# A change to a kernel

A Trainium2 kernel in raw Bass. Each change is traced through the code before it is run; then its result is given, and at the end why.

## The inputs

From the reference program:

~~~python
D_MODEL = 1024
BATCH = 1
SEQ = 512
DEPTH = 1
POOL_WINDOWS = (2, 4, 8, 16)
POOL_GROUPS = len(POOL_WINDOWS)
POOL_GROUP_W = 128
POOL_W = POOL_GROUPS * POOL_GROUP_W
N_HEADS = 8
HEAD_DIM = 64
N_KV_GROUPS = 2
HEADS_PER_GROUP = N_HEADS // N_KV_GROUPS
ATTN_W = N_HEADS * HEAD_DIM
KV_W = N_KV_GROUPS * HEAD_DIM
N_KV_SLOTS = 6
N_NSA_BRANCHES = 3
CMP_BLOCK = 32
CMP_STRIDE = 16
CMP_HIDDEN = 128
SEL_BLOCK = 64
N_SELECT = 16
WINDOW = 512
QUERY_CHUNK = 16
ROPE_THETA = 500000.0
ROT_DIM = HEAD_DIM // 4
N_MERGE = 2
D_FF = 2816
CONV_WIDTH = 3
IN_W = POOL_W + ATTN_W + N_KV_SLOTS * KV_W + N_HEADS * N_NSA_BRANCHES + N_MERGE * D_MODEL
RMS_EPS = 1e-6
NEG_INF = -1e30
SEL_FORCE = 1e9
DEPTH_2 = 2
MIX_WIDTH = D_MODEL
CONV_A_WIDTH = MIX_WIDTH // 4
DIFF_WIDTH = MIX_WIDTH // 2
CONF_WIDTH = MIX_WIDTH - CONV_A_WIDTH - DIFF_WIDTH
N_DIFF_HEADS = 4
DIFF_HEAD_DIM = DIFF_WIDTH // (2 * N_DIFF_HEADS)
DIFF_V_DIM = 2 * DIFF_HEAD_DIM
SHORT_CONV_K = 3
CONF_CONV_K = 31
def setup_inputs(seed=0):
    out = dict(first_inputs(seed))
    for name, value in second_inputs(seed + 1).items():
        if name != "x":
            out[name + "_2"] = value
    return out
def setup_inputs(seed=0):
    import zlib
    import numpy as np
    out = dict(_drawn_inputs(seed))
    spreads = {}
    factors = {'q_norm_g': 8.0,
     'k_norm_g': 8.0,
     'conv_b': 7.972,
     'glu_b_2': 8.0,
     'conf_dw_b_2': 4.279,
     'conf_ln_g_2': 21.213,
     'conf_ln_b_2': 22.175,
     'lam_k1_2': 5.535,
     'lam_k2_2': 8.0,
     'diff_subln_g_2': 5.237,
     'ffn_norm_g_2': 3.651,
     'final_norm_g_2': 7.992}
    for name, (base, spread) in spreads.items():
        noise = np.random.default_rng([zlib.crc32(name.encode()), seed]).standard_normal(out[name].shape)
        drawn = base * np.exp(spread * noise) if base else spread * noise
        out[name] = jnp.asarray(drawn.astype(out[name].dtype))
    for name, factor in factors.items():
        out[name] = (out[name] * factor).astype(out[name].dtype)
    return out
~~~

## The kernel

This version passes the check below. Parts that the changes do not touch are left out, as marked.

~~~python
from contextlib import ExitStack
import numpy as np
import concourse.bass as bass
from concourse import mybir
ALU = mybir.AluOpType
ACT = mybir.ActivationFunctionType
AX = mybir.AxisListType
F32 = mybir.dt.float32
F32R = mybir.dt.float32r
BF16 = mybir.dt.bfloat16
I32 = mybir.dt.int32
P = 128
S = 512
NT = S // P
D = 1024
# ... lines 16 to 19 left out
DOWN_CHUNKS = -(-KF // CB)
N_CMP = (S - 32) // 16 + 1
# ... lines 22 to 25 left out
MASKED = -1e30
# ... lines 27 to 40 left out
C = {}
# ... lines 42 to 62 left out
NU = 16
class Count:
    def __init__(self, const, terms=()):
        self.const, self.terms = const, tuple(terms)
    def __add__(self, n):
        return Count(self.const + n, self.terms)
    def loop(self, reg, step):
        return Count(self.const, self.terms + ((reg, step),))
    def half(self):
        assert all(s % 2 == 0 for _, s in self.terms)
        return Count(self.const // 2, [(r, s // 2) for r, s in self.terms])
    def even(self):
        assert all(s % 2 == 0 for _, s in self.terms)
        return self.const % 2
    def value(self, times=1):
        v = self.const * times
        for r, s in self.terms:
            v = r * (s * times) + v
        return v
    def low(self):
        return self.const
# ... lines 84 to 87 left out
def wait(eng, sem, count, times=1):
    if count.low() > 0:
        eng.wait_ge(sem, count.value(times))
def build(nc, x, positions, positions2, weights, par1, par2, consts, masks, w1, w2, pool_w, out):
    ctx = ExitStack()
    with ctx:
# ... lines 94 to 122 left out
        ybuf = sb("ybuf", [P, 2, S])
        BIG = top[0]
        UNIT = 4 * S
        def big(name, unit, shape, dt=F32):
            size = int(np.prod(shape[1:])) * 4
            assert unit * UNIT + size <= 48 * UNIT, name
            return at(name, shape, dt, BIG + unit * UNIT)
# ... lines 130 to 132 left out
        tmp2 = sb("tmp2", [P, 528])
# ... lines 134 to 137 left out
        ident = cst[:, C["ident"]:C["ident"] + P]
        rot1 = cst[:, C["rot1"]:C["rot1"] + P]
# ... lines 140 to 143 left out
        identb = msk[:, 0:P]
        causal = msk[:, P:2 * P]
        cmp_mask = msk[:, 2 * P:2 * P + 256]
# ... lines 147 to 153 left out
        mx8 = small[:, 24:32]
# ... lines 155 to 166 left out
        gates_t = small2[:, 0:96].rearrange("p (i c) -> p i c", i=NT)
        vct = small2[0:32, 96:224]
        kcf = small2[:, 224:256]
        vcf = small2[:, 256:288]
        kct = small2[:, 288:320]
        csq = small2[:, 320:352]
        cyn = small2[:, 352:384]
# ... lines 174 to 180 left out
        vt = big("vt", 10, [P, 2, NT, P])
        qall = big("qall", 12, [P, 4, S])
        qcur = big("qcur", 46, [P, S])
        cmp_p = big("cmp_p", 47, [P, 8, 32])
# ... lines 185 to 189 left out
        pt = big("pt", 20, [P, 2, NT, S])
# ... lines 191 to 202 left out
        lv = big("lv", 9, [P, 4, NT, P])
# ... lines 204 to 206 left out
        lpt = big("lpt", 21, [P, NT, S])
# ... lines 208 to 215 left out
        turns = big("turns", 9, [P, S])
        red = big("red", 10, [P, S])
        posi2 = big("posi2", 4, [P, S], I32)
# ... lines 219 to 225 stand in the diff
        stored = [sem(f"stored{i}") for i in range(2)]
        raw_landed = [sem(f"raw_landed{i}") for i in range(2)]
        x_landed = [sem(f"x_landed{i}") for i in range(2)]
        gains_landed = sem("gains_landed")
        par_landed = sem("par_landed")
        late_landed = sem("late_landed")
# ... lines 232 to 245 left out
        rot_in = sem("rot_in")
        rot_ready = sem("rot_ready")
        rot_read = sem("rot_read")
        tr_ready = sem("tr_ready")
        tr_read = sem("tr_read")
        sine_done = sem("sine_done")
        ready = {n: sem(n) for n in (
            "tables", "blk_ready", "hid_psum", "hid_ready", "cmp_psum", "cmp_copied", "vct_psum", "vct_ready",
            "pool_in", "pool_psum", "pool_hi", "pool_lo",
            "q_cur", "s_psum", "max_ready", "exp_ready", "p_ready", "pt_psum", "pt_ready", "pv_done", "o_psum",
            "o_hi", "o_lo", "c_psum", "c_sub", "c_exp", "c_probs", "c_tpsum", "c_tready",
# ... lines 257 to 261 left out
        R = ready
# ... lines 263 to 270 left out
        def _(sp):
# ... lines 272 to 287 left out
            for c in range(2):
                sp.dma_start(w1t[c][:, :, :], w1[c]).then_inc(late_landed, 16)
            sp.dma_start(posi2[:, :], positions2.partition_broadcast(P)).then_inc(late_landed, 16)
            sp.dma_start(pr2[:, :], par2).then_inc(late_landed, 16)
            sp.dma_start(msk[:, :], masks).then_inc(late_landed, 16)
            sp.dma_start(w2t[:, :, :], w2).then_inc(late_landed, 16)
            sp.dma_start(poolw[:, :, :], pool_w).then_inc(late_landed, 16)
# ... lines 295 to 322 left out
        def _(pool):
            def rest(t):
# ... lines 325 to 327 left out
                pool.tensor_tensor(wl[:, :, :].rearrange("p s n -> p (s n)")[:, two], raw_slot(t),
                                   wh[:, :, :].rearrange("p s n -> p (s n)")[:, two].bitcast(F32),
                                   ALU.subtract).then_inc(lo_ready, 1)
# ... lines 331 to 333 left out
        def _(pe):
            mm = pe.matmul
            def tile(t, n, kh, kl, blocks=CB, blk0=0, first=True, last=True, count=True, feed=None, mid=None,
# ... lines 337 to 356 left out
                if early < blocks:
# ... lines 358 to 363 left out
                    mm(b[:, :], wl[:, s, k * P:(k + 1) * P], kh(k), start=False, stop=True).then_inc(chunk_done, 1)
# ... lines 365 to 373 left out
            def products(t, n, kh, kl, blocks=CB, blk0=0, count=True):
# ... lines 375 to 378 left out
                for k in range(blocks):
                    w = wh[:, s, (blk0 + k) * P:(blk0 + k + 1) * P]
                    mm(b[:, :], w, kh(k), start=k == 0, stop=False)
                    mm(b[:, :], w, kl(k), start=False, stop=False)
# ... lines 383 to 385 left out
                for k in range(blocks):
                    i = mm(b[:, :], wl[:, s, (blk0 + k) * P:(blk0 + k + 1) * P], kh(k),
# ... lines 388 to 394 left out
            def stats(u, src, cols_, n=P, per=1, tiles=NT, start=lambda i: True):
                for i in range(tiles):
                    lists = src(i)
                    for a, s_ in enumerate(lists):
                        x_ = mm(STAT[0:n, per * i:per * (i + 1)], s_, cols_, start=a == 0, stop=a == len(lists) - 1)
                x_.then_inc(stat_ready, 1)
            def spread(u, src, n=P, tiles=NT, width=S):
                pe.wait_ge(recip_ready, (u + 1).value())
                wait(pe, bc_read, u)
                for i in range(tiles):
                    x_ = pe.transpose(BC[:, i * P:i * P + n], src(i), ident[0:n, 0:n])
                x_.then_inc(bc_ready, 1)
            def x_stats(u, feed):
                pe.wait_ge(xl_ready, (feed + KD).value())
                stats(u, lambda i: [sqacc[:, i * P:(i + 1) * P]], one)
            def x_spread(u):
# ... lines 411 to 418 stand in the diff
                wait(pe, root_ready, u)
                stats(u, lambda i: [sq[:, 0, i * P:(i + 1) * P]], halves, per=2)
            def head_spread(n):
                spread(Count(norm_of[n]), lambda i: pairs[:, i * P:(i + 1) * P])
            def rotate(n):
                pe.wait_ge(rot_in, rot_of[n] + 1)
                if rot_of[n]:
                    pe.wait_ge(rot_read, rot_of[n])
                mm(ROT[:, :], rot1, tmp[:, rot_of[n] % 2, :], start=True, stop=True).then_inc(rot_ready, 1)
            def turn(n):
# ... lines 429 to 434 stand in the diff
            def pool_mix(i):
                pe.wait_ge(R["pool_in"], i + 1)
                if i:
                    pe.wait_ge(R["pool_lo"], i)
                else:
                    pe.wait_ge(R["hid_ready"], 2)
                mm(POOLB[:, :], poolw[:, 3 - i, :], tmp[:, i % 2, :], start=True, stop=True).then_inc(R["pool_psum"], 1)
            def compress(c):
                pe.wait_ge(R["blk_ready"], c + 1)
                if c:
                    pe.wait_ge(R["hid_ready"], c)
                for l in range(16):
                    x_ = mm(POOLB[:, 0:2 * N_CMP], w1t[c][:, l, :],
                            blk[c][:, l, :, :].rearrange("p g n -> p (g n)"), start=l == 0, stop=l == 15)
                x_.then_inc(R["hid_psum"], 1)
            def compress_out(c):
                pe.wait_ge(R["hid_ready"], c + 1)
                if c:
                    pe.wait_ge(R["cmp_copied"], c)
                mm(STAT[:, 0:2 * N_CMP], w2t[:, c, :], hid, start=True, stop=True).then_inc(R["cmp_psum"], 1)
            def after(n):
# ... lines 456 to 460 left out
                if n - 1 in norm_of:
                    head_stats(n - 1)
                if n - 2 in rot_of:
# ... lines 464 to 521 stand in the diff
                        pe.wait_ge(R["exp_ready"], (U + (u - 1)).value())
                    s = SB[u % 2]
                    n = (i + 1) * P
                    mm(s[:, 0:n], qcur[g * 64:(g + 1) * 64, i * P:(i + 1) * P], kk[g * 64:(g + 1) * 64, b, 0:n],
                       start=True, stop=False)
                    mm(s[:, i * P:n], identb, causal, start=False, stop=True).then_inc(R["s_psum"], 1)
                def turn_probs(u):
# ... lines 529 to 532 left out
                    for c in range(i + 1):
                        x_ = pe.transpose(TB[u % 2][:, c * P:(c + 1) * P], probs[:, u % 4, c * P:(c + 1) * P], ident)
                    x_.then_inc(R["pt_psum"], 1)
                def values(w):
                    g, b = w // 2, w % 2
                    pe.wait_ge(R["pt_ready"], (U + (4 * w + 4)).value())
                    for c in range(NT):
                        x_ = mm(OUT[g * 64:(g + 1) * 64, c * P:S], vt[:, b, c, g * 64:(g + 1) * 64],
                                pt[:, w % 2, c, c * P:S], start=b == 0 and c == 0, stop=False)
# ... lines 542 to 552 stand in the diff
                        for g in range(2):
                            for i in range(NT):
                                x_ = pe.transpose(TR[0:32, i * P:(i + 1) * P], cmp_p[:, g * NT + i, :], ident)
                            x_.then_inc(R["c_tpsum"], 1)
                            if g == 0:
                                pe.wait_ge(R["c_tready"], trip(1, 2).value())
                    if u % 4 == 0 and u:
                        values(u // 4 - 1)
# ... lines 561 to 572 stand in the diff
                    for m in range(2):
                        xk(t + m, n + m)
                    for m in range(2):
                        tile(t + 2, n + (2 + m), lambda k: nh[:, k, :], lambda k: nl[:, k, :], blocks=4, blk0=4 * m,
# ... lines 577 to 603 left out
            with pe.Fori(0, LAYERS) as l:
# ... lines 605 to 609 left out
                def lam_sum():
                    pe.wait_ge(R["lam_in"], L1.value())
                    mm(POOLB[:, 0:2], ones, lamp, start=True, stop=True).then_inc(R["lam_psum"], 1)
# ... lines 613 to 617 left out
                def turn_v(h):
                    pe.wait_ge(tile_out, (N + (HEAD0 + 3 * h)).value())
                    pe.wait_ge(rot_read, (RO + (2 * h + 2)).value())
                    for c in range(NT):
                        x_ = pe.transpose(ROT[:, c * P:(c + 1) * P], ybuf[:, (HEAD0 - 1 + 3 * h) % 2,
                                                                          c * P:(c + 1) * P], ident)
                    x_.then_inc(tr_ready, 1)
                def rotate_l(i):
                    n = 4 + 3 * (i // 2) + i % 2
                    pe.wait_ge(tile_out, (N + (n + 1)).value())
                    if i % 2:
                        pe.wait_ge(rot_read, (RO + i).value())
                    else:
                        pe.wait_ge(tr_read, Count(3 + i // 2).loop(l, 4).value())
                    mm(ROT[:, :], rot2, ybuf[:, n % 2, :], start=True, stop=True).then_inc(rot_ready, 1)
                def score_l(h, i):
# ... lines 634 to 638 left out
                    for m in range(2):
# ... lines 640 to 644 left out
                        mm(SC[m][:, i * P:n], identb, causal, start=False, stop=True).then_inc(R["s_psum"], 1)
                def turn_l(h, i):
# ... lines 647 to 651 left out
                    for c in range(i + 1):
                        x_ = pe.transpose(OUT[:, c * P:(c + 1) * P], lp[:, i % 2, 0, c * P:(c + 1) * P], ident)
                    x_.then_inc(R["pt_psum"], 1)
                def values_l(h):
                    pe.wait_ge(R["pt_ready"], (TT + (4 * h + 4)).value())
                    pe.wait_ge(tr_read, Count(4 + h).loop(l, 4).value())
                    for c in range(NT):
                        x_ = mm(OUT[:, c * P:S], lv[:, h, c, :], lpt[:, c, c * P:S], start=c == 0, stop=c == 3)
                    x_.then_inc(R["o_psum"], 1)
# ... lines 661 to 709 left out
        def _(act):
            def copy(o, i, scale=1.0):
                return act.activation(o, i, ACT.Copy, scale=scale)
            def head(t):
# ... lines 714 to 716 left out
                copy(wh[:, s, :], raw_slot(t)).then_inc(hi_ready, 1)
            def root(u, n, parts=P, scale=1.0, eps=EPS, plain=False):
# ... lines 719 to 721 left out
                if plain:
                    copy(o, i, scale=scale).then_inc(root_ready, 1)
                else:
                    act.activation(o, i, ACT.Sqrt, scale=scale, bias=eps_ap(eps)[0:parts, :]).then_inc(root_ready, 1)
            def eps_ap(e):
                return small[:, 188:189] if e == EPS else small[:, 189:190]
            def flat(a):
                return a[:, :, :].rearrange("p k n -> p (k n)")
            def feed(m, k, g, n):
# ... lines 731 to 733 left out
                copy(flat(xh)[:, cols(m * S, S)], flat(xs)[:, cols(m * S, S)], scale=g)
                act.activation(sq[:, k.even(), :], flat(xs)[:, cols(m * S, S)], ACT.Square).then_inc(xh_ready, 1)
# ... lines 736 to 743 left out
            root(Count(0), NT, scale=1.0 / D)
            def sine(i):
                o, a = ((sin, red), (cos, red), (sin2, red2), (cos2, red2))[i]
                act.wait_ge(R["tables"], i + 1)
                act.activation(o[:, :], a[:, :], ACT.Sin).then_inc(sine_done, 1)
            def pool_head(i):
                g = 3 - i
                act.wait_ge(R["pool_psum"], i + 1)
                copy(poh[:, g, :], POOLB[:, :], scale=c1("pool_scale", g)).then_inc(R["pool_hi"], 1)
            def hidden_cmp(c):
                act.wait_ge(R["hid_psum"], c + 1)
                if c:
                    act.wait_ge(R["cmp_psum"], c)
                act.activation(hid, POOLB[:, 0:2 * N_CMP], ACT.Silu).then_inc(R["hid_ready"], 1)
            for n in range(N_IN):
                act.wait_ge(chunk_done, n + 1)
                head(Count(n + 2))
                act.wait_ge(tile_out, n + 1)
# ... lines 762 to 791 stand in the diff
                for c in range(2):
                    act.wait_ge(tile_out, (n + (c + 1)).value())
                    act.activation(ybuf[:, c, :], ybuf[:, c, :], ACT.Sigmoid).then_inc(R["mix_sig"], 1)
            def attention(trip, j):
                U, J = trip(0, NU), trip(0, 1)
                t, n = trip(T_IN, 3), trip(N_IN, 4)
                def exps(u):
                    n = (u % 4 + 1) * P
                    act.wait_ge(R["max_ready"], (U + (u + 1)).value())
                    if u >= 4:
                        act.wait_ge(R["pt_psum"], (U + (u - 3)).value())
                    act.activation(probs[:, u % 4, 0:n], SB[u % 2][:, 0:n], ACT.Exp, bias=negmx[:, u:u + 1],
                                   accum_out=rows[:, u:u + 1]).then_inc(R["exp_ready"], 1)
                def put(u):
                    i, w = u % 4, u // 4
                    act.wait_ge(R["pt_psum"], (U + (u + 1)).value())
                    if w >= 2 and i == 0:
                        act.wait_ge(R["pv_done"], trip(w - 1, 4).value())
                    copy(pt[:, w % 2, 0:i + 1, i * P:(i + 1) * P],
                         TB[u % 2][:, 0:(i + 1) * P].rearrange("p (c q) -> p c q", q=P)).then_inc(R["pt_ready"], 1)
                for u in range(NU + 2):
                    if u < NU:
                        exps(u)
                    if u == 1:
                        act.wait_ge(R["c_sub"], (J + 1).value())
                        act.activation(cmp_p[:, :, :], cmp_p[:, :, :], ACT.Exp).then_inc(R["c_exp"], 1)
                    if u >= 2:
                        put(u - 2)
                    if u == 5:
                        for g in range(2):
                            act.wait_ge(R["c_tpsum"], trip(g + 1, 2).value())
                            copy(cmp_pt[:, g, :], TR[0:32, :]).then_inc(R["c_tready"], 1)
                    if u == 6:
                        act.wait_ge(chunk_done, (t + 1).value())
                        head(t + 2)
                    if u == 12:
                        act.wait_ge(chunk_done, (t + 2).value())
                        head(t + 3)
                        gate(n)
                act.wait_ge(R["o_psum"], (J + 1).value())
                copy(flat(nh)[:, bass.ds(j * S, S)], OUT[:, :]).then_inc(R["o_hi"], 1)
                act.wait_ge(chunk_done, (t + 3).value())
                head(t + 4)
# ... lines 835 to 837 left out
            with act.Fori(0, 2) as r:
                for i in range(2):
# ... lines 840 to 846 left out
                    for c in range(2):
                        K = Count(2 * i + c).loop(r, 4)
                        act.wait_ge(R["mix_sum"], (K + 1).value())
                        copy(flat(mh)[:, bass.ds(K.value() * S, S)], (tmp2, tmp3)[c][:, 0:S]).then_inc(R["mix_hi"], 1)
            def out_and_ffn(t, n, u, feed0, gain, h0, first_block):
                with act.Fori(0, KD // 2) as r:
                    for m in range(2):
                        tt = (t + m).loop(r, 2)
                        act.wait_ge(chunk_done, (tt + 1).value())
# ... lines 856 to 871 left out
            def hidden(n, k, j, first_block):
# ... lines 873 to 878 left out
                copy(flat(hh)[:, cols(j * S, S)], tmp[:, 1, :]).then_inc(R["h_hi"], 1)
            def down(t, n, feed0, gain):
                with act.Fori(0, KD // 2) as r:
                    for c in range(2 * DOWN_CHUNKS):
                        tt = (t + c).loop(r, 2 * DOWN_CHUNKS)
# ... lines 884 to 971 left out
        def _(dve):
            tt, ts, stt = dve.tensor_tensor, dve.tensor_scalar, dve.scalar_tensor_tensor
# ... lines 974 to 977 left out
            flat = lambda a: a[:, :, :].rearrange("p k n -> p (k n)")
            def tile_of(a, m):
                return a[:, m, :] if isinstance(m, int) else flat(a)[:, bass.ds(m * S, S)]
            def feed(m, k, g):
# ... lines 982 to 984 left out
                tt(sqacc[:, :], sqacc[:, :], sq[:, k.even(), :], ALU.add).then_inc(xl_ready, 1)
# ... lines 986 to 989 left out
            def pair_recips(u, n, parts=P):
                dve.wait_ge(root_ready, (u + 1).value())
                dve.reciprocal(s_recip[0:parts, 0:n], s_root[0:parts, 0:n])
                dve.drain()
                dve.tensor_copy(pairs[0:parts, 0:64 * n].rearrange("p (u d) -> p u d", d=64),
                                s_recip[0:parts, 0:n].unsqueeze(2).to_broadcast([parts, n, 64])).then_inc(recip_ready, 1)
            def x_norm(u):
                recips(u, NT)
                dve.wait_ge(bc_ready, (u + 1).value())
                dve.tensor_copy(rstd[:, :], BC[:, :]).then_inc(bc_read, 1)
                dve.memset(sqacc[:, :], 0.0)
                dve.drain()
            def take(t, n, o, scale=None):
                dve.wait_ge(chunk_done, (t + 1).value())
                b = G[n.even()]
                if scale is None:
                    return tt(o, b[:, :], rstd[:, :], ALU.mult).then_inc(tile_out, 1)
                return mul3(o, b[:, :], scale, rstd[:, :]).then_inc(tile_out, 1)
            def tables(src, pf, an, tu, rd, inv, first):
# ... lines 1009 to 1014 left out
                for c in range(2):
# ... lines 1016 to 1036 left out
                    ts(rd[:, :], rd[:, :], -lim, None, ALU.max).then_inc(R["tables"], 1)
# ... lines 1038 to 1045 left out
            dve.memset(tmp2[:, :], 0.0).then_inc(R["zeroed"], 1)
# ... lines 1047 to 1052 left out
            ts(q_g8, c1("q_g"), 0.125, None, ALU.mult)
# ... lines 1054 to 1056 left out
            tables2 = tables(posi2, posf2, ang2, turns2, red2, cst[:, C["inv2"]:C["inv2"] + 1], 2)
            def normed(n, gain):
                i = n - 2
                dve.wait_ge(bc_ready, n)
                mul3(tmp[:, i % 2, :], ybuf[:, n % 2, :], gain, BC[:, :]).then_inc(bc_read, 1)
                dve.drain()
                tt(tmp3[:, 0:S], tmp[:, i % 2, :], cos[:, :], ALU.mult).then_inc(rot_in, 1)
            def rotated(i, dst):
                dve.wait_ge(rot_ready, i + 1)
                tt(tmp2[:, 0:S], ROT[:, :], sin[:, :], ALU.mult).then_inc(rot_read, 1)
                dve.drain()
                tt(dst, tmp2[:, 0:S], tmp3[:, 0:S], ALU.add)
            dsts = [kk[:, 0, :], kk[:, 1, :]] + [qall[:, c, :] for c in range(4)]
            gains = [c1("sel_g"), c1("win_g")] + [q_g8] * 4
# ... lines 1071 to 1077 stand in the diff
                a, b, w_ = tmp2, tmp3, 1
                while w_ < w:
                    dve.drain()
                    tt(b[:, 16:528], a[:, 16:528], a[:, 16 - w_:528 - w_], ALU.add)
                    a, b, w_ = b, a, 2 * w_
                dve.drain()
                if i >= 2:
                    dve.wait_ge(R["pool_psum"], i - 1)
                stt(out=tmp[:, i % 2, :], in0=a[:, 16:528], scalar=1.0 / w, in1=y, op0=ALU.mult, op1=ALU.subtract)
                tt(small2[:, 480:496], a[:, 16:32], cst[:, C["rcount"] + 16 * g:C["rcount"] + 16 * g + 16], ALU.mult)
                dve.drain()
                tt(tmp[:, i % 2, 0:16], small2[:, 480:496], y[:, 0:16], ALU.subtract).then_inc(R["pool_in"], 1)
            def pool_rest(i):
                g = 3 - i
                dve.wait_ge(R["pool_hi"], i + 1)
                stt(out=pol[:, g, :], in0=POOLB[:, :], scalar=c1("pool_scale", g), in1=poh[:, g, :].bitcast(F32),
                    op0=ALU.mult, op1=ALU.subtract).then_inc(R["pool_lo"], 1)
            def blocks(c, pe_name):
                e = pr1[:, P1[pe_name]:P1[pe_name] + 16].unsqueeze(2).to_broadcast([P, 16, N_CMP])
# ... lines 1097 to 1108 stand in the diff
                tt(kct[:, 0:31], csq[:, 0:31], ctm[:, 0:31], ALU.add).then_inc(rot_read, 1)
            def copy_cmp(c):
                dve.wait_ge(R["cmp_psum"], c + 1)
                for g in range(2):
                    x_ = dve.tensor_copy((kcf, vcf)[c][g * 64:(g + 1) * 64, 0:31],
                                         STAT[g * 64:(g + 1) * 64, g * 31:g * 31 + 31])
                x_.then_inc(R["cmp_copied"], 1)
            for n in range(N_IN):
                if 2 <= n - 1 < 8:
                    pair_recips(Count(n - 2), 8)
                take(Count(n), Count(n), kvraw[:, n, :] if n < 2 else ybuf[:, n % 2, :])
                if 2 <= n - 2 < 8:
                    rotated(n - 4, dsts[n - 4])
                if 2 <= n - 1 < 8:
                    normed(n - 1, gains[n - 3])
                if n < 2:
# ... lines 1125 to 1150 stand in the diff
            def gated(t, m, n, sig, half, o):
                dve.wait_ge(R["mix_sig"], (sig + (m + 1)).value())
                if m:
                    dve.wait_ge(chunk_done, (t + 3).value())
# ... lines 1155 to 1177 stand in the diff
                        .then_inc(R["max_ready"], 1)
                def scale(u):
                    g, b, i = u // 8, u // 4 % 2, u % 4
# ... lines 1181 to 1184 left out
                    ts(probs[:, u % 4, 0:n], probs[:, u % 4, 0:n], rinv[:, u:u + 1],
                       small2[:, bass.ds(j * 6 + (24 * i + 3 * g + 1 + b), 1)], ALU.mult, ALU.mult)\
                        .then_inc(R["p_ready"], 1)
# ... lines 1188 to 1195 stand in the diff
                        take(t + 1, n + 1, ybuf[:, 1, :])
                    if u == 15:
                        pool_gated(0)
                    if u == 2:
                        dve.wait_ge(R["c_exp"], (J + 1).value())
                        dve.tensor_reduce(sum8, cmp_p[:, :, :], AX.X, ALU.add)
                        dve.drain()
                        ts(sum8, sum8, 1e-30, None, ALU.max)
# ... lines 1204 to 1206 left out
                        for g in range(2):
                            for i in range(NT):
                                x_ = ts(cmp_p[:, g * NT + i, :], cmp_p[:, g * NT + i, :],
                                   fac8[:, g * NT + i:g * NT + i + 1],
                                   small2[:, bass.ds(j * 6 + (24 * i + 3 * g), 1)], ALU.mult, ALU.mult)
                        x_.then_inc(R["c_probs"], 1)
                dve.wait_ge(R["o_hi"], (J + 1).value())
                tt(flat(nl)[:, bass.ds(j * S, S)], OUT[:, :], flat(nh)[:, bass.ds(j * S, S)].bitcast(F32),
                   ALU.subtract).then_inc(R["o_lo"], 1)
# ... lines 1216 to 1222 stand in the diff
                    for c in range(2):
                        take(t + c, n + c, ybuf[:, c, :])
                    for c in range(2):
                        gated(t, c, n + (2 + c), Count(8 + 2 * i).loop(r, 4), Count(4 + i).loop(r, 2), tmp[:, c, :])
                        dve.drain()
                        tt((tmp2, tmp3)[c][:, 0:S], tmp[:, c, :], flat(pm)[:, bass.ds(r * (4 * S) + (2 * i + c) * S, S)],
                           ALU.add).then_inc(R["mix_sum"], 1)
                    for c in range(2):
                        K = Count(2 * i + c).loop(r, 4)
                        dve.wait_ge(R["mix_hi"], (K + 1).value())
                        tt(flat(ml)[:, bass.ds(K.value() * S, S)], (tmp2, tmp3)[c][:, 0:S],
                           flat(mh)[:, bass.ds(K.value() * S, S)].bitcast(F32), ALU.subtract).then_inc(R["mix_lo"], 1)
            def add_to_x(t, n, m):
                dve.wait_ge(chunk_done, (t + 1).value())
                tt(tile_of(xs, m), tile_of(xs, m), G[n.even()][:, :], ALU.add).then_inc(tile_out, 1)
# ... lines 1238 to 1250 left out
            def hidden(t, n, k, j, first_block):
                if first_block:
                    take(t, n, tmp2[:, 2:2 + S])
                    w = (lambda c: pr1[:, P1["conv_w"] + c:P1["conv_w"] + c + 1]) if isinstance(j, int) else \
                        (lambda c: pr1[:, bass.ds(j * 3 + (P1["conv_w"] + c), 1)])
# ... lines 1256 to 1263 left out
                    fma(tmp[:, 0, :], tmp2[:, 0:S], w(0), tmp3[:, 0:S]).then_inc(R["conv_ready"], 1)
# ... lines 1265 to 1269 left out
                tt(tmp[:, 1, :], tmp[:, 0, :], ybuf[:, 0, :], ALU.mult).then_inc(R["prod_ready"], 1)
                dve.wait_ge(R["h_hi"], (k + 1).value())
                tt(flat(hl)[:, cols(j * S, S)], tmp[:, 1, :], flat(hh)[:, cols(j * S, S)].bitcast(F32),
                   ALU.subtract).then_inc(R["h_lo"], 1)
# ... lines 1274 to 1286 left out
            with dve.Fori(0, LAYERS) as l:
# ... lines 1288 to 1291 left out
                dve.tensor_copy(par[:, :], pr2[:, bass.ds(l * NP2, NP2)]).then_inc(R["par_ready"], 1)
# ... lines 1293 to 1295 left out
                for c in range(2):
                    x_ = tt(lamp[:, c:c + 1], c2("lam", 2 * c), c2("lam", 2 * c + 1), ALU.mult)
                x_.then_inc(R["lam_in"], 1)
# ... lines 1299 to 1306 left out
                def rot_end(i):
                    dve.wait_ge(rot_ready, Count(8 + i).loop(l, 8).value())
                    tt(tmp2[:, 0:S], ROT[:, :], sin2[:, :], ALU.mult).then_inc(rot_read, 1)
# ... lines 1310 to 1313 left out
                def taps(n):
                    for k in range(tap[0], min(tap[0] + n, TAPS)):
                        dve.drain()
                        for c in range(2):
# ... lines 1318 to 1320 left out
                            else:
                                x_ = fma(conv[:, c, :], cpad[:, c, k:k + S], w, conv[:, c, :])
# ... lines 1323 to 1364 left out
                for n in range(T_LIN):
                    for half, (s, steps) in enumerate(layer_slots(n)):
# ... lines 1367 to 1376 left out
                        if s == 27:
                            dve.wait_ge(bc_ready, (U0 + 6).value())
                            for c in range(2):
                                x_ = tt(conv[:, c, :], conv[:, c, :], BC[:, :], ALU.subtract)
                            x_.then_inc(bc_read, 1)
# ... lines 1382 to 1397 left out
                    else:
# ... lines 1399 to 1411 left out
                        else:
                            take(tl, nl_, tmp3[:, 0:S])
                            dve.drain()
                            tt(ya[:, c, :], ya[:, c, :], tmp3[:, 0:S], ALU.mult).then_inc(R["ya_ready"], 1)
                assert tap[0] >= TAPS
                dve.wait_ge(bc_ready, (U0 + 7).value())
                for c in range(2):
                    x_ = mul3(conv[:, c, :], conv[:, c, :], c2("ln_g", c), BC[:, :]).then_inc(R["ln_scaled"], 1)
# ... lines 1420 to 1428 left out
            for m in range(KD):
                if m >= 2:
                    dve.wait_ge(stored[m % 2], 16 * (m // 2))
                mul3(ybuf[:, m % 2, :], xs[:, m, :], c2("next_g", m), rstd[:, :]).then_inc(R["out_ready"], 1)
def kernel(**inputs):
# ... lines 1434 to 1449 left out
        return np.concatenate([v, v])[:, None]
    w_in = g["w_in"][0]
    kv = w_in[:, 1024:1792].reshape(D, 6, P)
# ... lines 1453 to 1460 stand in the diff
    for gate, outputs in ((merge[:KD], blocks(g["w_pool_out"][0])), (merge[KD:], blocks(nsa_rows))):
        pairs = [gate.reshape(KD // 2, 2, CB, P, P), outputs.reshape(KD // 2, 1, CB, P, P)]
        stream.append(chunks(np.concatenate(pairs, 1).reshape(3 * KD // 2, CB, P, P)))
# ... lines 1464 to 1469 left out
    for l in range(LAYERS):
# ... lines 1471 to 1473 left out
        parts = [w[:, 2304:2816]]
        for h in range(4):
            parts += [ql[:, h], kl[:, h], w[:, 1792 + h * P:1920 + h * P]]
        for c in range(2):
            parts += [a[:, c * P:(c + 1) * P] for a in (a_c, a_x, a_b)]
        stream.append(chunks(blocks(np.concatenate(parts, 1))))
# ... lines 1480 to 1557 left out
~~~

## The check

Each version is built for the chip and then run in the instruction-level simulator with its race detector on. The run must end, and the outputs must be finite and agree with the reference within bounds. A version can fail by a data race, a semaphore race, a deadlock, NaN or inf, wrong values, a read of memory that it has not written, or a refusal by the build. The simulator fills memory that was never written with NaN and refuses most reads of bytes that still belong to an earlier tile. The race detector takes semaphore waits and drains, with what follows from them, as order. Queue order serves between TensorE's matmuls and transposes, except in the row-tile case below; on another engine it does not order a compute instruction's write after an earlier compute instruction's read, whatever the distance. It also counts as data races, when nothing orders them, two engines on one PSUM bank and 32-partition quadrant, reads included; two matmuls from different row tiles of one tiling mode into one bank and quadrant; and two Pool instructions in which different Q7 cores both read or both write the same 16 partitions, the cores being counted from each operand's start partition. A wait on an engine's compute instruction covers its earlier compute instructions. Most reads of SBUF or PSUM bytes last written under another tensor's name are refused, padding included.

## Change 1, to the kernel above

~~~diff
--- before.py
+++ after.py
@@ -219,7 +219,8 @@
         posf2 = big("posf2", 5, [P, S])
         ang2 = big("ang2", 6, [P, S])
         turns2 = big("turns2", 7, [P, S])
-        red2 = big("red2", 32, [P, S])
+        red2 = big("red2", 40, [P, S])
+        qcurs = [qcur, tmp2[:, 0:S]]
         bank = [ctx.enter_context(nc.psum_tensor(f"bank{i}", [P, S], F32)) for i in range(8)]
         G = bank[0:2]
         ROT, POOLB, TR, STAT, BC, OUT = bank[2], bank[3], bank[4], bank[5], bank[6], bank[7]
@@ -411,8 +412,8 @@
                 spread(u, lambda i: s_recip[:, i:i + 1].to_broadcast([P, P]))
             norm_of = {2: 1, 3: 2, 4: 3, 5: 4, 6: 5, 7: 6}
             rot_of = {n: i for i, n in enumerate((2, 3, 4, 5, 6, 7))}
-            tr_of = {8: 0, 9: 1, 10: 2}
-            pool_of = {11: 0, 12: 1, 13: 2, 14: 3}
+            tr_of = {12: 0, 13: 1, 14: 2}
+            pool_of = {8: 0, 9: 1, 10: 2, 11: 3}
             def head_stats(n):
                 u = Count(norm_of[n])
                 pe.wait_ge(sq_ready, norm_of[n])
@@ -429,6 +430,8 @@
                 pe.wait_ge(tile_out, n + 1)
                 if tr_of[n]:
                     pe.wait_ge(tr_read, tr_of[n])
+                else:
+                    pe.wait_ge(R["vct_ready"], 1)
                 for i in range(NT):
                     x_ = pe.transpose(TR[:, i * P:(i + 1) * P], ybuf[:, n % 2, i * P:(i + 1) * P], ident)
                 x_.then_inc(tr_ready, 1)
@@ -464,58 +467,51 @@
                     rotate(n - 2)
                 if n - 1 in tr_of:
                     turn(n - 1)
-                if n == 10:
+                if n == 9:
                     pe.wait_ge(late_landed, 16 * 7)
+                if n in (9, 10):
+                    compress(n - 9)
                 if n in (10, 11):
-                    compress(n - 10)
-                if n in (11, 12):
-                    compress_out(n - 11)
-                if n - 2 in pool_of:
-                    pool_mix(pool_of[n - 2])
-                if n == 13:
+                    compress_out(n - 10)
+                if n - 3 in pool_of:
+                    pool_mix(pool_of[n - 3])
+                if n == 12:
                     pe.wait_ge(sq_ready, 7)
                     pe.wait_ge(R["cmp_copied"], 2)
                     mm(STAT[0:32, 0:2], csq, halves, start=True, stop=True).then_inc(stat_ready, 1)
-                if n == 14:
+                    pe.transpose(TR[0:32, 0:P], vcf, ident).then_inc(R["vct_psum"], 1)
+                if n == 13:
                     pe.wait_ge(recip_ready, 8)
                     pe.wait_ge(bc_read, 7)
                     pe.transpose(BC[:, 0:32], pairs[0:32, 0:P], ident[0:32, 0:32]).then_inc(bc_ready, 1)
-                    pe.wait_ge(tr_read, 3)
-                    pe.transpose(TR[0:32, 0:P], vcf, ident).then_inc(R["vct_psum"], 1)
+                if n == 14:
+                    pe.wait_ge(rot_in, 7)
+                    pe.wait_ge(rot_read, 6)
+                    mm(ROT[:, 0:32], rot1, cyn, start=True, stop=True).then_inc(rot_ready, 1)
             for n in range(N_IN):
                 xk(Count(n), Count(n), feed=Count(0) if n == 0 else None, mid=lambda: after(n))
                 if n - 1 in norm_of:
                     head_spread(n - 1)
-            pe.wait_ge(rot_in, 7)
-            pe.wait_ge(rot_read, 6)
-            mm(ROT[:, 0:32], rot1, cyn, start=True, stop=True).then_inc(rot_ready, 1)
-            pool_mix(2)
-            pool_mix(3)
-            pe.wait_ge(R["vct_ready"], 1)
+            turn(14)
             pe.wait_ge(rot_read, 7)
             SB = [ROT, POOLB]
             TB = [STAT, BC]
             pe.wait_ge(R["pool_lo"], 4)
+            pe.wait_ge(tr_read, 3)
             def pool_branch(t, n):
                 for m in range(2):
                     yield from products(t + m, n + m, lambda k: xh[:, k, :], lambda k: xl[:, k, :])
                 for m in range(2):
                     yield from products(t + 2, n + (2 + m), lambda k: poh[:, k, :], lambda k: pol[:, k, :], blocks=4,
                                         blk0=4 * m, count=m == 1)
-            def attention(trip):
+            def attention(trip, i):
                 U, J = trip(0, NU), trip(0, 1)
                 filler = pool_branch(trip(T_IN, 3), trip(N_IN, 4))
                 def fill(n):
                     for _ in range(n):
                         next(filler)
                 pe.wait_ge(R["q_cur"], (J + 1).value())
-                for g in range(2):
-                    s = (TR, OUT)[g]
-                    mm(s[:, 0:P], identb, cmp_mask[:, g * P:(g + 1) * P], start=True, stop=False)
-                    for i in range(NT):
-                        x_ = mm(s[:, i * 32:(i + 1) * 32], qcur[g * 64:(g + 1) * 64, i * P:(i + 1) * P],
-                                kct[g * 64:(g + 1) * 64, :], start=False, stop=i == 3)
-                x_.then_inc(R["c_psum"], 1)
+                qcur = qcurs[i]
                 def score(u):
                     g, b, i = u // 8, u // 4 % 2, u % 4
                     if u >= 2:
@@ -542,11 +538,19 @@
                     x_.then_inc(R["pv_done"], 1)
                 score(0)
                 score(1)
+                for g in range(2):
+                    s = (TR, BC)[g]
+                    mm(s[:, 0:P], identb, cmp_mask[:, g * P:(g + 1) * P], start=True, stop=False)
+                    for qt in range(NT):
+                        x_ = mm(s[:, qt * 32:(qt + 1) * 32], qcur[g * 64:(g + 1) * 64, qt * P:(qt + 1) * P],
+                                kct[g * 64:(g + 1) * 64, :], start=False, stop=qt == 3)
+                x_.then_inc(R["c_psum"], 1)
                 fill(4)
                 for u in range(NU):
                     if u + 2 < NU:
                         score(u + 2)
-                    fill(2)
+                    if u < NU - 2:
+                        fill(2)
                     turn_probs(u)
                     if u == 3:
                         pe.wait_ge(R["c_probs"], (J + 1).value())
@@ -561,12 +565,13 @@
                         if u == 8:
                             pe.wait_ge(R["c_tready"], trip(2, 2).value())
                             mm(OUT[0:64, :], vct[:, 0:64], cmp_pt[:, 0, :], start=False, stop=True)
+                fill(4)
                 values(3)
                 mm(OUT[64:P, :], vct[:, 64:P], cmp_pt[:, 1, :], start=False, stop=True).then_inc(R["o_psum"], 1)
-                pe.wait_ge(R["o_lo"], (J + 1).value())
             with pe.Fori(0, 2) as r:
                 for i in range(2):
-                    attention(lambda const, step: Count(const + i * step).loop(r, 2 * step))
+                    attention(lambda const, step: Count(const + i * step).loop(r, 2 * step), i)
+            pe.wait_ge(R["o_lo"], 4)
             with pe.Fori(0, 2) as r:
                 for i in range(2):
                     t, n = Count(T_IN + 12 + 3 * i).loop(r, 6), Count(N_IN + 16 + 4 * i).loop(r, 8)
@@ -762,30 +767,26 @@
                 if 2 <= n < 8:
                     act.activation(sq[:, 0, :], ybuf[:, n % 2, :], ACT.Square).then_inc(sq_ready, 1)
                     root(Count(n - 1), 8, scale=1.0 / 64)
-                if 8 <= n < 10:
-                    act.wait_ge(tr_ready, n - 7)
-                    copy(vt[:, n - 8, :, :].rearrange("p i d -> p (i d)"), TR[:, :]).then_inc(tr_read, 1)
-                if n == 10:
-                    act.wait_ge(tr_ready, 3)
-                    act.activation(gates_t, TR[:, :].rearrange("p (i c) -> p i c", i=NT)[:, :, 0:24],
-                                   ACT.Sigmoid).then_inc(tr_read, 1)
+                if 12 <= n < 14:
+                    act.wait_ge(tr_ready, n - 11)
+                    copy(vt[:, n - 12, :, :].rearrange("p i d -> p (i d)"), TR[:, :]).then_inc(tr_read, 1)
                 if n in (0, 1):
                     sine(n)
-                if n in (10, 11):
-                    hidden_cmp(n - 10)
                 if n in (9, 10):
-                    sine(n - 7)
-                if n == 12:
+                    hidden_cmp(n - 9)
+                if n == 11:
                     act.wait_ge(R["cmp_copied"], 1)
                     act.activation(csq, kcf, ACT.Square).then_inc(sq_ready, 1)
-                if n == 13:
+                    act.wait_ge(R["vct_psum"], 1)
+                    copy(vct, TR[0:32, 0:P]).then_inc(R["vct_ready"], 1)
                     root(Count(7), 2, parts=32, scale=1.0 / 64)
-                if n >= 13:
-                    pool_head(n - 13)
-            act.wait_ge(R["vct_psum"], 1)
-            copy(vct, TR[0:32, 0:P]).then_inc(R["vct_ready"], 1)
-            pool_head(2)
-            pool_head(3)
+                if 10 <= n < 14:
+                    pool_head(n - 10)
+            act.wait_ge(tr_ready, 3)
+            act.activation(gates_t, TR[:, :].rearrange("p (i c) -> p i c", i=NT)[:, :, 0:24],
+                           ACT.Sigmoid).then_inc(tr_read, 1)
+            sine(2)
+            sine(3)
             TB = [STAT, BC]
             SB = [ROT, POOLB]
             def gate(n):
@@ -1071,7 +1072,7 @@
             def pooled(i):
                 g = 3 - i
                 w = 2 << g
-                y = ybuf[:, (11 + i) % 2, :]
+                y = ybuf[:, (8 + i) % 2, :]
                 dve.memset(tmp2[:, 0:16], 0.0)
                 dve.memset(tmp3[:, 0:16], 0.0)
                 dve.tensor_copy(tmp2[:, 16:528], y)
@@ -1097,12 +1098,14 @@
                 for g in range(2):
                     x_ = tt(blk[c][:, :, g, :], shifted[:, c, g, :].rearrange("p (b l) -> p l b", l=16), e, ALU.add)
                 x_.then_inc(R["blk_ready"], 1)
-            def key_cmp():
+            def key_norm():
                 dve.wait_ge(bc_ready, 8)
                 mul3(cyn[:, 0:32], kcf, c1("cmp_g"), BC[:, 0:32]).then_inc(bc_read, 1)
                 dve.drain()
-                ends = lambda a: a[:, 16:S].rearrange("p (b l) -> p b l", l=16)[:, :, 15]
                 tt(ctm[:, 0:31], cyn[:, 0:31], ends(cos), ALU.mult).then_inc(rot_in, 1)
+            def ends(a):
+                return a[:, 16:S].rearrange("p (b l) -> p b l", l=16)[:, :, 15]
+            def key_end():
                 dve.wait_ge(rot_ready, 7)
                 tt(csq[:, 0:31], ROT[:, 0:31], ends(sin), ALU.mult)
                 dve.drain()
@@ -1125,26 +1128,26 @@
                     next(tables1)
                 if n == 2:
                     dve.wait_ge(sine_done, 2)
-                if n == 9:
                     dve.wait_ge(shift_landed, 8 * 16)
                     blocks(0, "pe_k")
                     blocks(1, "pe_v")
-                if n in (9, 10):
-                    dve.wait_ge(late_landed, 16 * 7)
-                    next(tables2)
-                if n == 14:
-                    key_cmp()
-                if n >= 11:
-                    dve.drain()
-                    pooled(n - 11)
-                if n in (11, 12):
-                    copy_cmp(n - 11)
-                if n >= 13:
-                    pool_rest(n - 13)
+                if n in (10, 11):
+                    copy_cmp(n - 10)
+                if n == 12:
+                    pair_recips(Count(7), 2, parts=32)
                 if n == 13:
-                    pair_recips(Count(7), 2, parts=32)
-            pool_rest(2)
-            pool_rest(3)
+                    key_norm()
+                if 9 <= n < 13:
+                    dve.drain()
+                    pooled(n - 9)
+                    dve.drain()
+                if 11 <= n:
+                    pool_rest(n - 11)
+            key_end()
+            dve.tensor_copy(qcurs[0][:, :], qall[:, 0, :]).then_inc(R["q_cur"], 1)
+            dve.wait_ge(late_landed, 16 * 7)
+            next(tables2)
+            next(tables2)
             dve.wait_ge(sine_done, 4)
             dve.drain()
             SB = [ROT, POOLB]
@@ -1155,23 +1158,23 @@
                 else:
                     dve.wait_ge(half_done, (half + 1).value())
                 return tt(o, ybuf[:, m, :], G[n.even()][:, :], ALU.mult).then_inc(tile_out, 1)
-            def attention(trip, j):
+            def attention(trip, j, i):
                 U, J = trip(0, NU), trip(0, 1)
                 t, n = trip(T_IN, 3), trip(N_IN, 4)
                 def pool_gated(m):
                     gated(t, m, n + (2 + m), trip(0, 2), J, flat(pm)[:, bass.ds(j * (2 * S) + m * S, S)])
-                dve.tensor_copy(qcur[:, :], flat(qall)[:, bass.ds(j * S, S)]).then_inc(R["q_cur"], 1)
-                dve.wait_ge(R["c_psum"], (J + 1).value())
-                sc = [b[:, 0:P].rearrange("p (u n) -> p u n", n=32) for b in (TR, OUT)]
-                for g in range(2):
-                    dve.tensor_reduce(mx8[:, 4 * g:4 * g + 4], sc[g], AX.X, ALU.max)
-                dve.drain()
-                ts(mx8, mx8, MASKED / 1e5, None, ALU.max)
-                dve.drain()
-                for g in range(2):
-                    x_ = tt(cmp_p[:, 4 * g:4 * g + 4, :], sc[g],
-                            mx8[:, 4 * g:4 * g + 4].unsqueeze(2).to_broadcast([P, 4, 32]), ALU.subtract)
-                x_.then_inc(R["c_sub"], 1)
+                def compressed():
+                    dve.wait_ge(R["c_psum"], (J + 1).value())
+                    sc = [b[:, 0:P].rearrange("p (u n) -> p u n", n=32) for b in (TR, BC)]
+                    for g in range(2):
+                        dve.tensor_reduce(mx8[:, 4 * g:4 * g + 4], sc[g], AX.X, ALU.max)
+                    dve.drain()
+                    ts(mx8, mx8, MASKED / 1e5, None, ALU.max)
+                    dve.drain()
+                    for g in range(2):
+                        x_ = tt(cmp_p[:, 4 * g:4 * g + 4, :], sc[g],
+                                mx8[:, 4 * g:4 * g + 4].unsqueeze(2).to_broadcast([P, 4, 32]), ALU.subtract)
+                    x_.then_inc(R["c_sub"], 1)
                 def top(u):
                     dve.wait_ge(R["s_psum"], (U + (u + 1)).value())
                     dve.tensor_reduce(negmx[:, u:u + 1], SB[u % 2][:, 0:(u % 4 + 1) * P], AX.X, ALU.max, negate=True)\
@@ -1188,8 +1191,13 @@
                 for u in range(NU + 1):
                     if u < NU:
                         top(u)
+                    if u == 0:
+                        compressed()
                     if u >= 1:
                         scale(u - 1)
+                    if u == 13:
+                        dve.tensor_copy(qcurs[1 - i][:, :], flat(qall)[:, bass.ds(((j + 1) % 4) * S, S)])\
+                            .then_inc(R["q_cur"], 1)
                     if u == 6:
                         take(t, n, ybuf[:, 0, :])
                     if u == 12:
@@ -1216,7 +1224,7 @@
                 pool_gated(1)
             with dve.Fori(0, 2) as r:
                 for i in range(2):
-                    attention(lambda const, step: Count(const + i * step).loop(r, 2 * step), r * 2 + i)
+                    attention(lambda const, step: Count(const + i * step).loop(r, 2 * step), r * 2 + i, i)
             with dve.Fori(0, 2) as r:
                 for i in range(2):
                     t, n = Count(T_IN + 12 + 3 * i).loop(r, 6), Count(N_IN + 16 + 4 * i).loop(r, 8)
@@ -1453,8 +1461,8 @@
     q = w_in[:, 512:1024].reshape(D, 2, 4, 64).transpose(0, 2, 1, 3).reshape(D, 4, P)
     gates = np.zeros((D, P), np.float32)
     gates[:, :24] = w_in[:, 1792:1816].reshape(D, 2, 4, 3).transpose(0, 2, 1, 3).reshape(D, 24)
-    tiles = [kv[:, i] for i in (0, 1, 2, 4)] + [q[:, j] for j in range(4)] + [kv[:, 3], kv[:, 5], gates]
-    tiles += [w_in[:, g * P:(g + 1) * P] for g in (3, 2, 1, 0)]
+    tiles = [kv[:, i] for i in (0, 1, 2, 4)] + [q[:, j] for j in range(4)]
+    tiles += [w_in[:, g * P:(g + 1) * P] for g in (3, 2, 1, 0)] + [kv[:, 3], kv[:, 5], gates]
     stream = [chunks(blocks(np.concatenate(tiles, 1)))]
     merge = blocks(w_in[:, 1816:])
     nsa_rows = g["w_nsa_out"][0].reshape(2, 4, 64, D).transpose(1, 0, 2, 3).reshape(512, D)
~~~

### Trace

1. Hunks in order.
- `red2` moves from unit 32 to 40. `qcurs = [qcur, tmp2[:, 0:S]]` is new.
- `tr_of` becomes tiles 12 to 14 and `pool_of` tiles 8 to 11. `turn` waits on `vct_ready` before its first use of TR.
- PE `after(n)`: compress at n=9,10, compress_out at 10,11, pool_mix at 11 to 14, the csq statistics and vcf transpose at 12, BC at 13, ROT at 14. `turn(14)` and a wait on `tr_read` follow.
- PE attention: takes `i`, uses `qcurs[i]`; compressed scores go to TR and BC after score(1); fills are redistributed; the `o_lo` wait leaves the loop.
- ACT: vt copies, gates, vct, hidden_cmp, pool_head and sine(2), sine(3) move.
- DVE prologue: blocks at n=2, pooled at 9 to 12, pool_rest at 11 to 14, key_norm and key_end split, tables2 last, first q copy before attention.
- DVE attention: gets `i`, `compressed()` at u=0, q prefetch at u=13 into `qcurs[1 - i]`.
- Host: the tile order matches.

2. Units. A unit is 2048 bytes. The lines that give the other owners of units 4 to 7, 32 and 40 are left out, so overlap with `poh` or `pol` cannot be decided. No space is added: `qcurs[1]` reuses `tmp2`, 528 fp32 wide, of which 512 are used.

3. Prologue deadlock? ACT n=10 has hidden_cmp(1), needing `hid_psum` 2 and `cmp_psum` 1, both from PE n=10. It then has pool_head(0), needing `pool_psum` 1 from PE n=11. PE n=11 needs `hid_ready` 2 (ACT n=10, earlier), `cmp_copied` 1 (DVE n=10) and `pool_in` 1 (DVE n=9). ACT had already issued head(12). No cycle.
ACT n=11 waits on `vct_psum` from PE n=12. PE n=12 needs `pool_in` 2 (DVE n=10), `pool_lo` 1 (DVE n=11, fed by ACT n=10), `sq_ready` 7 (before ACT's wait) and `cmp_copied` 2 (DVE n=11). That closes.
PE n=13 needs `vct_ready` 1, `tr_of[12] == 0`, `pool_lo` 2 (DVE n=12) and `recip_ready` 8 (DVE n=12, after ACT n=11's root). PE n=14 needs `rot_in` 7 from key_norm at DVE n=13, `pool_lo` 3 and `tr_read` 1. After the loop, `turn(14)` needs `tile_out` 15 and `tr_read` 2. All are met. The placement of the shift DMAs that DVE n=2 awaits is left out.

4. Does pooled clobber anything? pooled(0) at n=9 reads `ybuf[:, 0]`, tile 8, after rotated(5) has consumed `tmp3` and after a drain. `tmp[:, 0]` was read by the rotate that `rot_ready` 5 covers; `tmp[:, 1]` by the one `rot_ready` 6 covers. pooled(2) waits on `pool_psum` 1, pooled(3) on 2. The drain after pooled orders the next take into ybuf. key_end reads `ctm` after a drain. These close.

5. PE attention banks. BC is read by `compressed()`, then written by turn_probs(1), whose operand comes from scale(1) at DVE u=2, after `c_sub`. The exact wait is in left-out lines, but `p_ready` is incremented by `scale`. For the next trip, put(15) read BC and values(3) waits for `pt_ready` U+16. TR is covered by `c_tready`. OUT is first written by values(0), behind `pt_ready` U+4. That put follows ACT's `o_hi` copy and the new trip's DVE scales, which follow `o_lo`. The dropped wait is harmless.

6. Fill count: before, 4 + 16·2 = 36. Now 4 + 14·2 + 4 = 36. The generator is neither exhausted early nor left unfinished.

7. q prefetch as intended. With i=0, DVE would write `tmp2` at u=13 while PE reads `qcur`; with i=1 the reverse. The older buffer's readers finished before `s_psum` U+16 of the previous trip, which top(15) awaited. `q_cur` reads 1 before trip J=0 and one more each trip, matching `(J + 1)`. The design is sound only if `1 - i` names the other buffer.

8. Is `i` still the parameter at u=13? DVE `attention(trip, j, i)` runs `for u in range(NU + 1)`. At `if u == 2`, directly in the same function body, stand `for g in range(2):` and `for i in range(NT):` with `x_ = ts(cmp_p[:, g * NT + i, :], ...`. Neither is inside a nested def. `scale(u)` has its own local `i`, but this loop rebinds the parameter, and it leaves i = NT - 1 = 3.
At u=13, `qcurs[1 - i]` is therefore `qcurs[-2]`, which in a list of two is `qcurs[0]`, that is `qcur`. Python raises no error. This happens in both traced copies of the body.
PE's attention also has a `for i in range(NT)` at u=3, but there `qcur = qcurs[i]` was bound first, so PE is unaffected.

9. Consequence in the first trip, i=0, J=0. PE uses `qcurs[0]`. DVE at u=13 has passed top(13), so it waited on `s_psum` 14: scores 0 to 13 are complete. It then runs `dve.tensor_copy(qcurs[1 - i][:, :], ...)` over all 512 columns of `qcur`.
PE still has score(14), reading `qcur[64:128, 256:384]`, and score(15), reading `qcur[64:128, 384:512]`. score(15) is issued at PE u=13 and waits for `exp_ready` 14. That exp needs `max_ready` 14, from top(13), which precedes the copy. So nothing makes score(15) wait for the copy.
In the other direction, DVE sees score(15) only through `s_psum` 16 in top(15), at u=15. scale(12), before the copy, depends on exps(12) only. The take at u=12 waits on `chunk_done` t+2, whose matmul (24 of the 36 fills if they divide evenly) comes before score(15). Even if some left-out line shifted that count, `half_done` is awaited only at u=15. The read and the write of `qcur` are unordered.

10. Further effects. `tmp2` never receives a query tile, so the i=1 trip scores against leftover pool sums or table data: finite wrong values, met later. The operand `((j + 1) % 4) * S` uses a remainder of a loop register; whether the builder lowers that is not shown.

11. Weighing. The race on `qcur` between DVE's copy at u=13 and PE's score(15) comes in the first attention trip, on every schedule, as no wait joins them. The wrong queries in the second trip come after it. The build risk from `%` and the hidden unit overlaps are only possibilities. The forecast is a data race.

Verdict before the run: it fails with a data race (chance of passing: 3 in 100).

### Result

The version failed with a data race.

~~~text
RaceCondition: Single-core race (core 0)
WRITE(qcur_81) without proper synchronization with prior op READ(qcur_81) which is PE instruction #618, but this WRITE is only synchronized with PE instructions through #609.
Prior Instruction I-1133 :  PE Matmult wait:S[exp_ready]>=R[PE_tmp_1130] out=[dt.float32@bank2_set:[[512, 128], [1, 384]]] in=[dt.float32@kk_78_set+66048:[[1024, 64], [1, 384]], dt.float32@qcur_81_set+33024:[[512, 64], [1, 128]]] start_tensor_calc=True stop_tensor_calc=False tile_size=(64, 128) tile_position=(64, 0) 
Current Instruction I-6466 : DVE TensorCopy out=[dt.float32@qcur_81_set:[[512, 128], [1, 512]]] in=[dt.float32@qall_80_set:R[DVE_tmp_6471][[2048, 128], [1, 512]]]  update:S[q_cur]++1
~~~

## Trying a fix

Steps 8 and 9 found this: `for i in range(NT)` rebinds the parameter, so DVE's I-6466 writes `qcur_81`, unordered with PE's #618 (I-1133), beyond #609. The loop needs its own name; PE's similar loop follows its `qcurs[i]` and is harmless.

~~~diff
--- before.py
+++ after.py
@@ -1214,8 +1214,8 @@
                         dve.drain()
                         for g in range(2):
-                            for i in range(NT):
-                                x_ = ts(cmp_p[:, g * NT + i, :], cmp_p[:, g * NT + i, :],
-                                   fac8[:, g * NT + i:g * NT + i + 1],
-                                   small2[:, bass.ds(j * 6 + (24 * i + 3 * g), 1)], ALU.mult, ALU.mult)
+                            for qt in range(NT):
+                                x_ = ts(cmp_p[:, g * NT + qt, :], cmp_p[:, g * NT + qt, :],
+                                   fac8[:, g * NT + qt:g * NT + qt + 1],
+                                   small2[:, bass.ds(j * 6 + (24 * qt + 3 * g), 1)], ALU.mult, ALU.mult)
                         x_.then_inc(R["c_probs"], 1)
                 dve.wait_ge(R["o_hi"], (J + 1).value())
~~~

With `i` kept, the copy at u=13 goes to the buffer that PE does not read in this trip; its earlier readers finished before `s_psum` reached the previous trip's 16. No count or space changes. The new exposure is `tmp2` as a query tile: a left-out use of it inside attention, or a fault in later trips that the race hid, could still fail the run. Both look less likely than a pass. Chance of passing: 86 in 100.

The patched version passed the check.

The pass confirms that a private name for the loop variable cures the fault: the prefetch at `u == 13` now fills the buffer that PE is not reading, and the second buffer gets its query tile. No order was added and no overlap given up. The forecast's doubt about left-out uses of `tmp2` did not come true in the check; the patched version was not run on a chip. PE's like-named loop stays, harmless where it stands.

## Why change 1 failed

The check states the rule: a DVE write after a PE read of the same bytes needs a wait that covers the read. Before the change, DVE refilled `qcur` only at the start of a trip; from the second trip on that followed `o_hi`, and so `o_psum`, which PE raises after all its scores.

A chip could meet the race: engines run independently (the Trainium skill, "Trainium Architecture — The Big Picture"), so the copy could land before PE's read. Whatever the timing, `tmp2` would never get a query tile, so the second trip's scores would be wrong.

The trace in hindsight. The forecast was right, by the real cause. Steps 8 and 9 decided it, and both hold. Step 9 named score(14) and score(15) as unfinished but argued mainly from score(15); the reported read is score(14), issued at PE u=12 after waiting for `exp_ready` U+13. The fills recount to 36 both ways. The "24 of the 36 fills if they divide evenly" in step 9 rested on left-out lines, as did parts of steps 2, 3 and 5. "table data" in step 10 was a guess. Its "leftover pool sums" is wrong by the printed lines: the last `pooled` call has w = 2, so its one sum goes to `tmp3`, and `tmp2` keeps 16 zeros and the unsummed tile `y`. The patched version keeps `% 4`, `red2` at unit 40 and the moved prologue, and passes, which settles those doubts for the check. The wrong queries of step 10 are gone from it.

To carry over. When a change passes an index into a Python body that emits instructions, look for any loop or assignment in that same body which rebinds the name before its last use, and evaluate the index, negative values included, at the instruction that uses it.
